# A change to a kernel

A Trainium2 kernel in Tile. Each change is traced through the code before it is run; then its result is given, and at the end why.

## The inputs

From the reference program:

~~~python
D_MODEL = 2048
BATCH = 1
SEQ = 256
DEPTH = 1
CHUNK = 64
Q_BLOCK = 128
ROPE_THETA = 500000.0
EPS = 1e-6
NEG_INF = -1e30
N_BRANCHES = 2
MLA_HEADS = 8
MLA_NOPE = 128
MLA_ROPE = 64
MLA_V = 128
MLA_Q_RANK = 512
MLA_KV_RANK = 256
DSA_HEADS = 8
DSA_KV_HEADS = 2
DSA_GROUP = DSA_HEADS // DSA_KV_HEADS
DSA_HEAD_DIM = 128
DSA_ROT = DSA_HEAD_DIM // 4
IDX_HEADS = 16
IDX_DIM = 64
IDX_ROT = IDX_DIM // 4
DSA_TOPK_MAX = 256
PEER_HEADS = 8
PEER_N_KEYS = 128
PEER_N_EXPERTS = PEER_N_KEYS * PEER_N_KEYS
PEER_KEY_DIM = 128
PEER_TOPK = 16
PEER_TOKEN_BLOCK = 128
IN_SIZES = (
    MLA_Q_RANK,
    MLA_KV_RANK,
    MLA_ROPE,
    DSA_HEADS * DSA_HEAD_DIM,
    DSA_KV_HEADS * DSA_HEAD_DIM,
    DSA_KV_HEADS * DSA_HEAD_DIM,
    IDX_HEADS * IDX_DIM,
    IDX_DIM,
    IDX_HEADS,
    N_BRANCHES * D_MODEL,
)
IN_WIDTH = sum(IN_SIZES)
D_MIX = D_MODEL
MLSTM_WIDTH = D_MIX // 2
MLSTM_HEADS = 4
MLSTM_HEAD_DIM = MLSTM_WIDTH // MLSTM_HEADS
MLSTM_CHUNK = 128
CONV_WIDTH = 4
def setup_inputs(seed=0):
    out = dict(first_inputs(seed))
    for name, value in second_inputs(seed + 1).items():
        if name != "x":
            out[name + "_2"] = value
    return out
def setup_inputs(seed=0):
    import zlib
    import numpy as np
    out = dict(_drawn_inputs(seed))
    spreads = {}
    factors = {}
    for name, (base, spread) in spreads.items():
        noise = np.random.default_rng([zlib.crc32(name.encode()), seed]).standard_normal(out[name].shape)
        drawn = base * np.exp(spread * noise) if base else spread * noise
        out[name] = __import__('jax').numpy.asarray(drawn.astype(out[name].dtype))
    for name, factor in factors.items():
        out[name] = (out[name] * factor).astype(out[name].dtype)
    return out
~~~

## The kernel

This version passes the check below. Parts that the changes do not touch are left out, as marked.

~~~python
from contextlib import ExitStack
import numpy as np
import concourse.bass as bass
import concourse.tile as tile
from concourse import mybir
dt = mybir.dt
F32, F32R, F16, U32, I32 = dt.float32, dt.float32r, dt.float16, dt.uint32, dt.int32
AF = mybir.ActivationFunctionType
OP = mybir.AluOpType
AX = mybir.AxisListType
P = 128
T = 256
TB = 2
D = 2048
KD = D // P
EPS = 1e-6
LOW = -3.0e38
class Ctx:
    def __init__(self, ctx, tc):
        self.tc, self.nc = tc, tc.nc
        nc = self.nc
        pool = lambda name, bufs, **kw: ctx.enter_context(tc.tile_pool(name=name, bufs=bufs, **kw))
        self.const = pool("const", 1)
        self.state = pool("state", 1)
        self.wp = pool("weights", 2)
        self.ps = pool("psum", 2, space=bass.MemoryType.PSUM)
        it = self.const.tile([P, P], F32, name="iota_f")
# ... lines 28 to 30 left out
        self.ident = self.const.tile([P, P], F32, name="ident")
        nc.vector.tensor_scalar(self.ident, it, 0.0, None, op0=OP.is_equal)
        self.iota = self.const.tile([P, P], F16, name="iota_h")
        nc.gpsimd.iota(self.iota, pattern=[[1, P]], base=0, channel_multiplier=0,
                       allow_small_or_imprecise_dtypes=True)
        self.half_pi = self.const.tile([P, 1], F32, name="half_pi")
        nc.vector.memset(self.half_pi, float(np.pi / 2))
        self.x = self.state.tile([P, TB, D], F32, name="x")
        self.sq = self.state.tile([P, TB, 4], F32, name="x_sq")
        self.bg = []
        self.late = []
    def defer(self, fn):
        self.late.append(fn)
    def flush(self):
        late, self.late = self.late, []
        for fn in late:
            fn()
    def load_x(self, src):
        for c in range(4):
            for tb in range(TB):
                cc = slice(c * 512, (c + 1) * 512)
                self.nc.sync.dma_start(self.x[:, tb, cc], src[tb * P:(tb + 1) * P, cc])
                self.square(tb, c)
    def square(self, tb, c):
        junk = self.wp.tile([P, 512], F32, name="junk", tag="two_a", bufs=2)
        self.nc.scalar.activation(junk, self.x[:, tb, c * 512:(c + 1) * 512], AF.Square,
                                  accum_out=self.sq[:, tb, c:c + 1])
    def add_x(self, tb, c, ps, last=True):
        xx = self.x[:, tb, c * 512:(c + 1) * 512]
        self.nc.vector.tensor_tensor(xx, xx, ps, op=OP.add)
        if last:
            self.square(tb, c)
    def rstd_x(self):
        ss = self.wp.tile([P, TB], F32, name="ss", bufs=2)
        self.nc.vector.tensor_reduce(ss, self.sq, AX.X, OP.add)
        return self.rsqrt(ss, 1.0 / D, TB)
    def step(self, n):
        idle = 0
        while n > 0 and idle < len(self.bg):
            lane = self.bg.pop(0)
            try:
                took = next(lane)
            except StopIteration:
                continue
            self.bg.append(lane)
            n -= took
            idle = 0 if took else idle + 1
    def lane(self):
        chain = []
        def run():
            while True:
                while not chain:
                    yield 0
                x = chain.pop(0)
                if x is None:
                    return
                yield from x
        self.bg.append(run())
        return chain
    def drain(self):
        while self.bg:
            self.step(1)
    def weights(self, src, n=D, pool=0):
        nc = self.nc
        raw = self.wp.tile([P, D], F32, name="w_raw", bufs=2)
        nc.sync.dma_start(raw[:, :n], src)
        hi = self.wp.tile([P, D], F32R, name="w_hi", bufs=2)
        lo = self.wp.tile([P, D], F32R, name="w_lo", bufs=2)
        nc.scalar.copy(hi[:, :n], raw[:, :n])
        if pool:
            nc.gpsimd.tensor_tensor(lo[:, n - pool:n], raw[:, n - pool:n], hi[:, n - pool:n].bitcast(F32), op=OP.subtract)
        m = n - pool
        nc.vector.tensor_tensor(lo[:, :m], raw[:, :m], hi[:, :m].bitcast(F32), op=OP.subtract)
        return hi, lo
    def mm3(self, out, ah, al, bh, bl, start, stop):
        mm = self.nc.tensor.matmul
        mm(out, lhsT=ah, rhs=bh, start=start, stop=False)
        mm(out, lhsT=ah, rhs=bl, start=False, stop=False)
        mm(out, lhsT=al, rhs=bh, start=False, stop=stop)
    def split(self, hi, lo, src):
        self.nc.scalar.copy(hi, src)
        self.nc.vector.tensor_tensor(lo, src, hi.bitcast(F32), op=OP.subtract)
    def rstd(self, src, n, name):
        nc = self.nc
        junk = self.wp.tile([P, D], F32, name="junk", tag="big", bufs=2)
        ss = self.wp.tile([P, 1], F32, name=name, tag="rs", bufs=2)
        nc.scalar.activation(junk[:, :n], src, AF.Square, accum_out=ss)
        return self.rsqrt(ss, 1.0 / n)
    def rsqrt(self, ss, scale, w=1, p=P):
        nc = self.nc
        new = lambda nm: self.wp.tile([P, w], F32, name=nm, tag=nm + str(w), bufs=2)[:p]
        m = new("rs_m")
        nc.vector.tensor_scalar(m, ss, scale, EPS, op0=OP.mult, op1=OP.add)
        r = new("rs_r")
        nc.scalar.activation(r, m, AF.Sqrt)
        nc.vector.reciprocal(r, r)
        q = new("rs_q")
        nc.vector.tensor_tensor(q, r, r, op=OP.mult)
        nc.vector.tensor_tensor(q, q, m, op=OP.mult)
        nc.vector.tensor_scalar(q, q, -0.5, 1.5, op0=OP.mult, op1=OP.add)
        o = new("rs_o")
        nc.vector.tensor_tensor(o, r, q, op=OP.mult)
        return o
    def hT(self):
        return (self.state.tile([P, KD, T], F32R, name="hT_hi"),
                self.state.tile([P, KD, T], F32R, name="hT_lo"))
    def norm_T(self, g):
        nc = self.nc
        gt = self.wp.tile([P, KD], F32, name="gain_col", bufs=1)
# ... lines 140 to 142 left out
        for c in range(4):
            n = [self.wp.tile([P, 512], F32, name="normed", tag="two_a", bufs=2) for _ in range(TB)]
            for tb in range(TB):
                nc.vector.tensor_scalar(n[tb], self.x[:, tb, c * 512:(c + 1) * 512], rs[:, tb:tb + 1], None, op0=OP.mult)
            for i in range(0, 4, 2):
                ps = self.ps.tile([P, 2, T], F32, name="ps_g", bufs=2)
# ... lines 149 to 157 left out
    def norm_x(self, gb, dst=None):
        rs = self.rstd_x()
        for c in range(4):
            for tb in range(TB):
                cc = slice(c * 512, (c + 1) * 512)
                o = self.x[:, tb, cc]
                self.nc.vector.scalar_tensor_tensor(o, o, rs[:, tb:tb + 1], gb[:, cc], op0=OP.mult, op1=OP.mult)
                if dst is None:
                    self.square(tb, c)
                else:
                    self.nc.sync.dma_start(dst[tb * P:(tb + 1) * P, cc], o)
SEL = 16
NH = 8
HK = NH * SEL
GS = 2.0 ** 15
def peer(K, g, wq, keys, u, v, g_out, dst=None, later=None):
# ... lines 174 to 176 left out
    rp = ctx.enter_context(K.tc.tile_pool(name="route", bufs=1))
    kt = rp.tile([P, keys.shape[1], P], F32, name="keysT", tag="acts", bufs=4)
    nc.gpsimd.dma_start(kt, keys)
    hh, hl = K.norm_T(g)
    i1T = rp.tile([P, T], F32, name="i1T")
    i2T = rp.tile([P, T], F16, name="i2T")
    gh = rp.tile([P, T], F16, name="g_hi")
    gl = rp.tile([P, T], F16, name="g_lo")
    iota16 = rp.tile([P, SEL], F32, name="iota16")
    nc.vector.tensor_copy(iota16, K.iota[:, :SEL])
    vals = rp.tile([P, TB, 2 * NH, SEL], F32, name="vals")
    idx = rp.tile([P, TB, 2 * NH, SEL], U32, name="idx")
    def top16(vals, idx, s):
        nc.vector.max(vals[:, 0:8], s)
        nc.vector.max_index(idx[:, 0:8], vals[:, 0:8], s)
        nc.vector.match_replace(s, vals[:, 0:8], s, LOW)
        nc.vector.max(vals[:, 8:16], s)
        nc.vector.max_index(idx[:, 8:16], vals[:, 8:16], s)
    def first_tops(S, hp):
        for tb in range(TB):
            top16(vals[:, tb, hp], idx[:, tb, hp], S[:, tb])
            yield 1.0
    def cols(ps, w):
        for k in range(KD):
            K.mm3(ps, w[0][:, k * P:(k + 1) * P], w[1][:, k * P:(k + 1) * P],
                  hh[:, k], hl[:, k], k == 0, k == KD - 1)
    chain = K.lane()
    def scores(q, qt):
        halves = 2 if split_heads else 1
        sp = [K.ps.tile([P, TB, P], F32, name="ps_g", bufs=2) for _ in range(halves)]
# ... lines 207 to 214 left out
        for h in range(halves):
            S = rp.tile([P, TB, P], F32, name="scores", bufs=2)
# ... lines 217 to 219 left out
    for q in range(nq):
        w = K.weights(wq[q], pool=512)
        ps = K.ps.tile([P, T], F32, name="ps_u", bufs=2)
        cols(ps, w)
        qt = rp.tile([P, T], F32, name="qT", bufs=2)
# ... lines 225 to 230 left out
    RECTS = ((0, 1, 16), (1, 3, 8), (4, 4, 4), (8, 8, 2))
    NC = sum(n * m for _, n, m in RECTS)
    def routing(tb):
# ... lines 234 to 238 left out
        cand = K.wp.tile([P, NH, NC], F32, name="cand", tag="big", bufs=2)
        o = 0
        for a0, n, m in RECTS:
            B = [P, NH, n, m]
# ... lines 243 to 247 left out
        tv = rp.tile([P, NH, SEL], F32, name="tv")
        ti = rp.tile([P, NH, SEL], U32, name="ti")
# ... lines 250 to 252 left out
        new = lambda name, d=F32: rp.tile([P, NH, SEL], d, name=name)
# ... lines 254 to 256 left out
        p_, m1, ms, m3 = new("pos"), new("m1"), new("ms"), new("m3")
# ... lines 258 to 262 left out
        v.tensor_scalar(m3, p_, 56.0, None, op0=OP.is_ge)
        v.tensor_tensor(ms, ms, m3, op=OP.add)
        v.scalar_tensor_tensor(m3, ms, 2.0, m1, op0=OP.mult, op1=OP.add)
# ... lines 266 to 273 left out
        sm = rp.tile([P, NH], F32, name="sm")
        v.tensor_reduce(sm, dif, AX.X, OP.add)
        v.reciprocal(sm, sm)
        G = dif
        v.tensor_tensor(G, dif, sm[:, :, None].to_broadcast([P, NH, SEL]), op=OP.mult)
        yield 1.2
        sel = []
        for half, pf in enumerate((p_, m1)):
            oh = K.wp.tile([P, NH, SEL, SEL], F32, name="oh", tag="big", bufs=2)
# ... lines 283 to 289 left out
        idx2 = rp.tile([P, 2, HK], F32, name="idx2")
        for half in range(2):
            v.tensor_reduce(idx2[:, half], sel[half].rearrange("p h k a -> p (h k) a"), AX.X, OP.add)
            yield 2.2
        ps = K.ps.tile([P, 4, P], F32, name="ps_g", bufs=2)
# ... lines 295 to 304 left out
    NJ = 64
    TG = 8
    st = {}
    def gates(r, on_pool):
        def prepare(t0):
            oh1 = K.wp.tile([P, TG, P], F16, name="oh1", tag="two_a", bufs=2)
# ... lines 311 to 313 left out
            oh2 = rp.tile([P, TG, NJ], F16, name="oh2", bufs=2)
# ... lines 315 to 317 left out
            rh = rp.tile([P, TG, NJ], F16, name="rh", bufs=2)
            rl = rp.tile([P, TG, NJ], F16, name="rl", bufs=2)
# ... lines 320 to 322 left out
        def use(t0, oh1, rh, rl):
            ps = K.ps.tile([P, TG, NJ], F32, name="ps_g", bufs=2)
# ... lines 325 to 354 left out
    for r in range(2):
        st.update(done=0, groups=0, A=[rp.tile([P, 16, T], F32, name="acts", tag="acts", bufs=4) for _ in range(4)])
        K.bg.append(gates(r, 8 if r else 5))
        for jp in range(NJ // 2):
            ps = K.ps.tile([P, 2, T], F32, name="ps_u", bufs=2)
# ... lines 360 to 365 left out
            if tg:
                tmp = K.wp.tile([P, 2, T], F32, name="act_tmp", tag="two_b", bufs=2)
# ... lines 368 to 375 left out
        for dh in range(2):
            acc = [[K.ps.tile([P, 512], F32, name="ps_v", bufs=4) for _ in range(2)] for _ in range(TB)]
            for jp in range(NJ // 2):
                wh, wl = K.weights(v[dh, r * NJ // 2 + jp])
                a = st["A"][jp // 8][:, (2 * jp) % 16:(2 * jp) % 16 + 2]
                ch = K.wp.tile([P, 2, T], F32R, name="coef_hi", tag="two_a", bufs=2)
                cl = K.wp.tile([P, 2, T], F32R, name="coef_lo", tag="two_b", bufs=2)
# ... lines 383 to 395 left out
    gb = rp.tile([P, D], F32, name="gain", tag="acts", bufs=4)
    nc.sync.dma_start(gb, bass.AP(tensor=g_out.tensor, offset=g_out.offset, ap=[[0, P], [1, D]]))
    K.norm_x(gb, dst)
    ctx.close()
NEG = -1.0e30
TWO_PI_SCALES = (2.0 ** 22, 2.0 ** 11, 1.0)
ROUND = 1.5 * 2.0 ** 23
def two_pi_parts(scale, n=4):
    from fractions import Fraction
    pi2 = Fraction(628318530717958647692528676655900576839433879875021, 10 ** 50)
    rest, parts = pi2 * Fraction(scale), []
    for _ in range(n):
# ... lines 408 to 415 left out
    return parts
def reduce_angle(K, r, n, scales=TWO_PI_SCALES):
    nc = K.nc
    for s in scales:
        nc.vector.tensor_scalar(n, r, 1.0 / (2.0 * np.pi * s), ROUND, op0=OP.mult, op1=OP.add)
        nc.vector.tensor_scalar(n, n, ROUND, None, op0=OP.subtract)
        for c in two_pi_parts(s):
            nc.vector.scalar_tensor_tensor(r, n, -c, r, op0=OP.mult, op1=OP.add)
        yield 2
    nc.vector.tensor_scalar(r, r, 3.1415925, -3.1415925, op0=OP.min, op1=OP.max)
def mix1(K, I):
    nc, tc, ctx = K.nc, K.tc, ExitStack()
    mp = ctx.enter_context(tc.tile_pool(name="mix1", bufs=1))
    wt = lambda shape, name, bufs=2, dtype=F32, tag=None: mp.tile(shape, dtype, name=name, tag=tag or name, bufs=bufs)
    b8 = lambda shape, name, dtype=F32: mp.tile(shape, dtype, name=name, tag="b8", bufs=5)
    ps_g = lambda shape: K.ps.tile(shape, F32, name="ps_g", bufs=2)
    ps_u = lambda shape: K.ps.tile(shape, F32, name="ps_u", bufs=2)
    ps_v = lambda shape: K.ps.tile(shape, F32, name="ps_v", bufs=4)
    perm = wt([P, 3, P], "perm", 1)
    nc.gpsimd.dma_start(perm, I["rope_perm"])
    inv = wt([P, 3], "inv", 1)
    nc.gpsimd.dma_start(inv, I["rope_inv"])
    posi = K.wp.tile([P, T], I32, name="posi", tag="two_a", bufs=2)
    pap = I["positions"]
    nc.gpsimd.dma_start(posi, bass.AP(tensor=pap.tensor, offset=pap.offset, ap=[[0, P], [1, T]]))
    gq = K.wp.tile([P, 512], F32, name="gq", tag="two_b", bufs=2)
    nc.gpsimd.dma_start(gq, bass.AP(tensor=I["mla_q_norm_g"].tensor, offset=I["mla_q_norm_g"].offset, ap=[[0, P], [1, 512]]))
    gkv = K.wp.tile([P, 256], F32, name="gkv", tag="two_b", bufs=2)
    nc.gpsimd.dma_start(gkv, bass.AP(tensor=I["mla_kv_norm_g"].tensor, offset=I["mla_kv_norm_g"].offset, ap=[[0, P], [1, 256]]))
    mask = wt([P, TB, T], "mask", 1)
    nc.vector.memset(mask, 0.0)
    nc.vector.memset(mask[0:64, 0, 64:P], NEG)
    nc.vector.memset(mask[0:64, 1, 192:T], NEG)
    hh, hl = K.norm_T(I["norm_mix_g"])
    cosF = wt([P, 3, T], "cosF", 1)
    sinF = wt([P, 3, T], "sinF", 1)
    def tables():
        pos = K.wp.tile([P, T], F32, name="pos", tag="two_a", bufs=2)
        nc.vector.tensor_copy(pos, posi)
        n = K.wp.tile([P, D], F32, name="ang_n", tag="big", bufs=2)[:, :3 * T].rearrange("p (k t) -> p k t", k=3)
        for k in range(3):
            nc.vector.tensor_scalar(cosF[:, k], pos, inv[:, k:k + 1], None, op0=OP.mult)
        yield 1
        yield from reduce_angle(K, cosF, n)
        nc.scalar.activation(sinF, cosF, AF.Sin)
        nc.vector.scalar_tensor_tensor(n, cosF, -1.0, cosF, op0=OP.mult, op1=OP.max)
        nc.scalar.activation(cosF, n, AF.Sin, bias=K.half_pi, scale=-1.0)
        yield 1
    def rows(src, n, kg, step=2):
        ps = [ps_v([P, 512]) for _ in range(TB)]
        for i in range(KD // kg):
            wh, wl = K.weights(src[i], kg * n)
            for kk in range(kg):
                k = i * kg + kk
                for tb in range(TB):
                    tt = slice(tb * P, (tb + 1) * P)
                    cc = slice(kk * n, (kk + 1) * n)
                    K.mm3(ps[tb][:, :n], hh[:, k, tt], hl[:, k, tt], wh[:, cc], wl[:, cc], k == 0, k == KD - 1)
            if i == 1:
                K.flush()
            K.step(step)
        return ps
    def cols(out, w, off, nk, bh, bl):
        for k in range(nk):
            cc = slice(off + k * P, off + (k + 1) * P)
            K.mm3(out, w[0][:, cc], w[1][:, cc], bh[:, k], bl[:, k], k == 0, k == nk - 1)
    def norm_rows(ps, n, g, dst):
        nk = n // P
        nms = []
        for tb in range(TB):
            r = K.rstd(ps[tb][:, :n], n, "rs")
            nm = K.wp.tile([P, 512], F32, name="normed", tag="two_a", bufs=2)[:, :n]
            nc.vector.scalar_tensor_tensor(nm, ps[tb][:, :n], r, g, op0=OP.mult, op1=OP.mult)
            nms.append(nm)
        def rest():
            for tb, nm in enumerate(nms):
                pt = ps_g([P, 4, P])
                for i in range(nk):
                    nc.tensor.transpose(pt[:, i], nm[:, i * P:(i + 1) * P], K.ident)
                K.split(dst[:, 0, :, tb * P:(tb + 1) * P], dst[:, 1, :, tb * P:(tb + 1) * P], pt[:, :nk])
        K.defer(rest)
    def rope(dst, ps, kind, then=None):
        raw = K.wp.tile([P, T], F32, name="rope_raw", tag="two_a", bufs=2)
        nc.scalar.copy(raw, ps)
        def rest():
            pp = ps_g([P, T])
            nc.tensor.matmul(pp, lhsT=perm[:, kind], rhs=raw, start=True, stop=True)
            m = wt([P, T], "rope_m", 3, tag="one")
            nc.vector.tensor_tensor(m, pp, sinF[:, kind], op=OP.mult)
            nc.gpsimd.tensor_tensor(raw, raw, cosF[:, kind], op=OP.mult)
            nc.vector.tensor_tensor(dst, raw, m, op=OP.add)
            if then:
                then()
# ... lines 509 to 515 left out
    ps = rows(I["in_kv"], 272, 4, 3)
# ... lines 517 to 519 left out
    ps = rows(I["in_dv"], 256, 8)
# ... lines 521 to 528 left out
    def in_t(i):
        w = K.weights(I["in_t"][i])
        ps = ps_u([P, T])
        cols(ps, w, 0, KD, hh, hl)
        K.flush()
        return ps
    def pads(dst, ps, kind):
        tmp = K.wp.tile([P, T], F32, name="pad_tmp", tag="two_a", bufs=2)
        def then():
            nc.scalar.copy(dst[0:64, 0], tmp[0:64])
            nc.scalar.copy(dst[64:P, 1], tmp[64:P])
        rope(tmp, ps, kind, then)
    pads(kpe, in_t(0), 0)
    qn = b8([P, 8, T], "q_nope")
    qp = K.wp.tile([P, 4, T], F32, name="q_pe", tag="big", bufs=2)
# ... lines 544 to 556 left out
        ps = ps_u([P, T])
# ... lines 558 to 570 left out
    def attention(dst, scores, V, scale, bias):
        for hp in range(4):
            pT = wt([P, 2, TB, T], "probsT", 1, tag="four")
            for tb in range(TB):
                n = (tb + 1) * P
                S = ps_v([P, 2, T])
# ... lines 577 to 579 left out
                e = K.wp.tile([P, 2, T], F32, name="probs", tag="two_b", bufs=2)
# ... lines 581 to 614 left out
    def mla_scores(S, h, tb, n):
        tt = slice(tb * P, (tb + 1) * P)
        nc.tensor.matmul(S, lhsT=qn[:, h, tt], rhs=kn[:, h, :n], start=True, stop=False)
        nc.tensor.matmul(S, lhsT=qp[:, h // 2, tt], rhs=kpe[:, h % 2, :n], start=False, stop=True)
# ... lines 619 to 624 left out
    iq = K.wp.tile([P, 8, T], F32, name="iq", tag="big", bufs=2)
# ... lines 626 to 631 left out
    sel = wt([P, TB, T], "sel", 1)
# ... lines 633 to 660 left out
    def dsa_scores(S, h, tb, n):
        nc.tensor.matmul(S, lhsT=dq[:, h, tb * P:(tb + 1) * P], rhs=dkT[:, h // 4, :n], start=True, stop=True)
# ... lines 663 to 667 left out
    def gate(i, dst):
        w = K.weights(I["in_gates"][i])
        ps = ps_u([P, T])
        cols(ps, w, 0, KD, hh, hl)
        nc.scalar.activation(dst, ps, AF.Sigmoid)
# ... lines 673 to 677 left out
    for src in (oa, ob):
# ... lines 679 to 685 left out
        ps = ps_v([P, 2, T])
# ... lines 687 to 697 left out
def out_proj(K, src, hh, hl, order=((0, 1, 2, 3),), per=1, ready=None):
    for c0 in range(0, 4, per):
        ps = [[K.ps.tile([P, 512], F32, name="ps_v", bufs=4) for _ in range(TB)] for _ in range(per)]
        for part, groups in enumerate(order):
# ... lines 702 to 717 left out
NB = 32
MH = 4
# ... lines 720 to 734 left out
def s5_prepare(K, I, dram):
    nc, v = K.nc, K.nc.vector
    prm = K.wp.tile([P, 64, NB], F32, name="s5_prm", tag="big", bufs=2)
# ... lines 738 to 741 left out
    br, bi = new(16).rearrange("p a b -> p (a b)"), new(16).rearrange("p a b -> p (a b)")
    nc.gpsimd.dma_start(prm[:, 3:35].rearrange("p a b -> p (a b)"), I["s5_b"])
    t, x, th, ar, ai, den, fr, fi, u = (new() for _ in range(9))
# ... lines 745 to 756 left out
    nc.scalar.activation(c, t, AF.Sin, bias=K.half_pi, scale=-1.0)
# ... lines 758 to 765 left out
    v.tensor_tensor(fr, ar, lr, op=OP.mult)
    v.tensor_tensor(t, ai, li, op=OP.mult)
    v.tensor_tensor(fr, fr, t, op=OP.add)
    v.tensor_tensor(fr, fr, den, op=OP.mult)
    v.tensor_tensor(fi, ai, lr, op=OP.mult)
    v.tensor_tensor(t, ar, li, op=OP.mult)
    v.tensor_tensor(fi, fi, t, op=OP.subtract)
    v.tensor_tensor(fi, fi, den, op=OP.mult)
    yield 3
    Z = K.wp.tile([P, 2, NB, 32], F32, name="s5_z", tag="big", bufs=2)
    v.memset(Z, 0.0)
    bc = lambda a: a[:, :, None].to_broadcast([P, NB, 16])
    b3 = lambda a: a.rearrange("p (b h) -> p b h", h=16)
    w1 = K.wp.tile([P, NB, 16], F32, name="s5_w1", tag="two_b", bufs=2)
    w2 = K.wp.tile([P, NB, 16], F32, name="s5_w2", tag="two_b", bufs=2)
    for part, (f1, f2, op) in enumerate(((fr, fi, OP.subtract), (fi, fr, OP.add))):
        v.tensor_tensor(w1, b3(br), bc(f1), op=OP.mult)
        v.tensor_tensor(w2, b3(bi), bc(f2), op=OP.mult)
        for g in range(2):
            h = slice(g * 64, (g + 1) * 64)
            v.tensor_tensor(Z[h, part, :, g * 16:(g + 1) * 16], w1[h], w2[h], op=op)
        yield 3
    for i in range(4):
        ps = K.ps.tile([P, 2, 2, P], F32, name="ps_g", bufs=2)
        for k in range(2):
            for part in range(2):
                nc.tensor.transpose(ps[:, k, part], Z[:, part, 8 * i + 4 * k:8 * i + 4 * k + 4].rearrange("p a b -> p (a b)"), K.ident)
        st = K.wp.tile([P, 2, 2, P], F32, name="s5_st", tag="two_b", bufs=2)
        nc.scalar.copy(st, ps)
        nc.gpsimd.dma_start(dram["bt"][:, i * 512:(i + 1) * 512], st.rearrange("p a b c -> p (a b c)"))
        yield 2
    nc.gpsimd.dma_start(dram["mag"], mag)
    v.tensor_copy(pw[0][0], c)
    v.tensor_copy(pw[0][1], s)
    for k in range(1, 8):
        (a, b), (a2, b2) = pw[k - 1], pw[k]
        v.tensor_tensor(t, b, b, op=OP.mult)
        v.tensor_tensor(a2, a, a, op=OP.mult)
        v.tensor_tensor(a2, a2, t, op=OP.subtract)
        v.scalar_tensor_tensor(b2, a, 2.0, b, op0=OP.mult, op1=OP.mult)
        v.tensor_tensor(t, a2, a2, op=OP.mult)
# ... lines 807 to 812 left out
    CH = 2
    g = nc.gpsimd
    for ch in range(NB // CH):
        bb = slice(ch * CH, (ch + 1) * CH)
        buf = K.wp.tile([P, 2, CH, 2, T], F32, name="s5_tab", tag="big", bufs=2)
# ... lines 818 to 820 left out
        for k in range(8):
            n = 2 ** k
            B = [P, CH, 2, n]
# ... lines 824 to 829 left out
def s5_dram(K, ctx):
    dp = ctx.enter_context(K.tc.tile_pool(name="s5_dram", bufs=1, space=bass.MemoryType.DRAM))
    return dict(bt=dp.tile([P, D], F32, name="s5_bt"), mag=dp.tile([P, NB], F32, name="s5_mag"),
                tab=dp.tile([NB, P, 2 * T], F32, name="s5_rot"))
def mix2(K, I, dram):
    nc, tc, ctx = K.nc, K.tc, ExitStack()
    v, act, pe, g = nc.vector, nc.scalar, nc.tensor, nc.gpsimd
    mp = ctx.enter_context(tc.tile_pool(name="mix2", bufs=1))
    wt = lambda shape, name, bufs=1, dtype=F32, tag=None: mp.tile(shape, dtype, name=name, tag=tag or name, bufs=bufs)
    ps_g = lambda shape: K.ps.tile(shape, F32, name="ps_g", bufs=2)
    ps_u = lambda shape: K.ps.tile(shape, F32, name="ps_u", bufs=2)
    ps_v = lambda shape: K.ps.tile(shape, F32, name="ps_v", bufs=4)
    hh, hl = K.norm_T(I["norm1_g"])
    def load(shape, name, src, tag=None):
        t = wt(shape, name, tag=tag) if tag != "big" else K.wp.tile(shape, F32, name=name, tag="big", bufs=2)
        nc.gpsimd.dma_start(t, src)
        return t
    bt = load([P, 8, 2, P], "bt", dram["bt"].rearrange("p (a b c) -> p a b c", a=8, b=2), "big")
    ct = load([P, NB, 2, 32], "ct", I["s5_c"], "big")
    glu = load([P, 8, 2, P], "glu", I["s5_glu"])
    mag = load([P, NB], "mag", dram["mag"])
    dd = load([P, 8], "s5_dd", I["s5_d"])
    cw = load([P, 16, 4], "conv_w", I["conv_w"])
    ng = load([P, 8], "ml_g", I["mlstm_norm_g"])
    bg_ap = I["b_gates"]
    bgt = load([P, 8], "b_gates", bass.AP(tensor=bg_ap.tensor, offset=bg_ap.offset, ap=[[0, P], [1, 8]]))
    maskT = wt([P, P], "maskT")
    v.tensor_scalar(maskT, K.diff, 0.0, NEG, op0=OP.is_lt, op1=OP.mult)
    def in_cols(src):
        w = K.weights(src)
        ps = ps_u([P, T])
        for k in range(KD):
            cc = slice(k * P, (k + 1) * P)
            K.mm3(ps, w[0][:, cc], w[1][:, cc], hh[:, k], hl[:, k], k == 0, k == KD - 1)
        return ps
    uT = wt([P, 8, T], "uT")
# ... lines 866 to 868 left out
    def s5_in(b):
        i, q = divmod(b, 4)
        tab = wt([P, 2, T], "rot", 3)
        nc.sync.dma_start(tab, dram["tab"][b].rearrange("p (c t) -> p c t", c=2))
        rots[b] = cb, sb = [tab[:, k:k + 1].to_broadcast([P, 2, T]) for k in range(2)]
        rows = slice(32 * q, 32 * q + 32)
        px = ps_v([P, 2, T])
        for part in range(2):
            pe.matmul(px[:, part], lhsT=bt[rows, i, part], rhs=uT[rows, i], start=True, stop=True,
                      tile_position=(32 * q, 0))
        m1, m2 = wt([P, 2, T], "m1", 2), wt([P, 2, T], "m2", 2)
        v.tensor_tensor(m1, px, cb, op=OP.mult)
        v.tensor_tensor(m2, px, sb, op=OP.mult)
        X[b] = xt = K.wp.tile([P, 2, T], F32, name="s5_xt", tag="two_a", bufs=2)
        g.tensor_tensor(xt[:, 0], m1[:, 0], m2[:, 1], op=OP.add)
        g.tensor_tensor(xt[:, 1], m2[:, 0], m1[:, 1], op=OP.subtract)
    def s5_scan(b):
        xt = X.pop(b)
        cb, sb = rots.pop(b)
        mb = mag[:, b:b + 1].to_broadcast([P, T])
        st = wt([P, 2, T], "m1", 2)
        for part in range(2):
            v.tensor_tensor_scan(st[:, part], mb, xt[:, part], 0.0, op0=OP.mult, op1=OP.add)
        m3 = wt([P, 2, T], "m2", 2)
        m4 = K.wp.tile([P, 2, T], F32, name="s5_m4", tag="two_a", bufs=2)
        g.tensor_tensor(m3, st, cb, op=OP.mult)
        g.tensor_tensor(m4, st, sb, op=OP.mult)
        S[b] = m3, m4
    def s5_out(b):
        i, q = divmod(b, 4)
        rows = slice(32 * q, 32 * q + 32)
        m3, m4 = S.pop(b)
        s = K.wp.tile([P, 2, T], F32, name="s5_s", tag="two_b", bufs=2)
        v.tensor_tensor(s[:, 0], m3[:, 0], m4[:, 1], op=OP.add)
        v.tensor_tensor(s[:, 1], m3[:, 1], m4[:, 0], op=OP.subtract)
        if q == 0:
            Y[i] = ps_v([P, T])
        return lambda: s5_y(b, s)
    def s5_y(b, s):
        i, q = divmod(b, 4)
        rows = slice(32 * q, 32 * q + 32)
        for part in range(2):
            pe.matmul(Y[i][rows], lhsT=ct[:, b, part], rhs=s[:, part], start=part == 0, stop=part == 1,
                      tile_position=(0, 32 * q))
        if q < 3:
            return None
        yy = wt([P, T], "s5y", 2)
        v.scalar_tensor_tensor(yy, uT[:, i], dd[:, i:i + 1], Y.pop(i), op0=OP.mult, op1=OP.add)
        act.activation(yy, yy, AF.Gelu)
        return lambda: s5_glu(i, yy)
    def s5_glu(i, yy):
        ab = ps_g([P, 2, T])
        for part in range(2):
            pe.matmul(ab[:, part], lhsT=glu[:, i, part], rhs=yy, start=True, stop=True)
        sg = wt([P, T], "s5sg", 2)
        act.activation(sg, ab[:, 1], AF.Sigmoid)
        v.tensor_tensor(ys[:, i], sg, ab[:, 0], op=OP.mult)
    def s5():
        todo = []
        for n in range(NB + 2):
            while n < NB and n // 4 >= have["u"]:
                yield 0
            todo = [f for f in [fn() for fn in todo] if f]
            if n < NB:
                s5_in(n)
            if 1 <= n <= NB:
                s5_scan(n - 1)
            if n >= 2:
                todo.append(s5_out(n - 2))
            yield 3.4
        while todo:
            todo = [f for f in [fn() for fn in todo] if f]
            yield 0.5
    K.bg.append(s5())
    for i in range(8):
        act.copy(uT[:, i], in_cols(I["in2_u"][i]))
        have["u"] = i + 1
        K.step(3.4)
    va = wt([P, TB, MH, 257], "v_aug")
    v.memset(va[:, :, :, 256:257], 1.0)
    gate = wt([P, TB, 8], "gate")
    sel = wt([4, MH, P], "sel")
    v.tensor_copy(sel, K.ident[0:4, 0:4, None].to_broadcast([4, MH, P]))
    R = {}
    for c in range(3):
        ps = [ps_u([P, 512]) for _ in range(TB)]
        for i in range(4):
            wh, wl = K.weights(I["in2_v"][c * 4 + i], 4 * 344)
            for kk in range(4):
                k = 4 * i + kk
                cc = slice(kk * 344, (kk + 1) * 344)
                for tb in range(TB):
                    tt = slice(tb * P, (tb + 1) * P)
                    K.mm3(ps[tb][:, :344], hh[:, k, tt], hl[:, k, tt], wh[:, cc], wl[:, cc], k == 0, k == KD - 1)
            K.step(2.3)
        for tb in range(TB):
            a = c * 344
            while a < min((c + 1) * 344, 1024):
                h, o = divmod(a, 256)
                n = min(256 - o, (c + 1) * 344 - a)
                act.copy(va[:, tb, h, o:o + n], ps[tb][:, a - c * 344:a - c * 344 + n])
                a += n
            if c == 2:
# ... lines 972 to 976 left out
        ps = ps_g([4, 2, T])
# ... lines 978 to 1030 left out
    def conv(dst, ps, i):
        y = wt([P, T], "conv_y", 2, tag="s5y")
        act.activation(y, ps, AF.Copy, scale=cw[:, i, 3:4])
        for j in range(3):
            n = 3 - j
            v.scalar_tensor_tensor(y[:, n:], ps[:, :T - n], cw[:, i, j:j + 1], y[:, n:], op0=OP.mult, op1=OP.add)
        act.activation(dst, y, AF.Silu)
    def head(h):
# ... lines 1039 to 1050 left out
        W = wt([P, 2, P], "W", 2, tag="m2")
# ... lines 1052 to 1060 left out
        st = ps_g([P, 2, P])
# ... lines 1062 to 1093 left out
    def heads():
        for h in range(MH):
            while ready["h"] <= h:
                yield 0
            yield from head(h)
    K.bg.append(heads())
    for i in range(8):
        act.activation(so[:, i], in_cols(I["in2_o"][i]), AF.Sigmoid)
        K.step(3.4)
    for h in range(MH):
        for i in range(4):
            dst = (qT if i < 2 else kT)[:, 2 * h + i % 2]
            conv(dst, in_cols(I["in2_qk"][4 * h + i]), 4 * h + i)
            K.step(3.4)
        ready["h"] = h + 1
    ch, cl = K.hT()
    def before(part):
        if part == 1:
            K.drain()
        src, k = (ys, 8) if part == 0 else (so, 0)
        for q in range(0, 8, 4):
            K.split(ch[:, k + q:k + q + 4], cl[:, k + q:k + q + 4], src[:, q:q + 4])
    out_proj(K, I["w_out_2"], ch, cl, ((2, 3), (0, 1)), 2, before)
    ctx.close()
def _ws(w):
    d, c = w.shape
    return np.ascontiguousarray(w.reshape(d // 128, 128, c // 128, 128).transpose(2, 1, 0, 3)).reshape(c // 128, 128, d)
def _rows(w, kg):
    d, n = w.shape
    return np.ascontiguousarray(w.reshape(d // (128 * kg), kg, 128, n).transpose(0, 2, 1, 3)).reshape(-1, 128, kg * n)
def _chunks(w, n, kg):
    return np.concatenate([_rows(w[:, i:i + n], kg) for i in range(0, w.shape[1], n)])
def rope_constants():
    f = 500000.0 ** (-(np.arange(32) * 2.0) / 64)
    perm = np.zeros((128, 3, 128), np.float32)
    inv = np.zeros((128, 3), np.float32)
    for kind, (block, rot) in enumerate(((64, 64), (128, 32), (64, 16))):
        half = rot // 2
        for p in range(128):
            i = p % block
            if i < rot:
                inv[p, kind] = f[(i % half) * (32 // half)]
                if i < half:
                    perm[p + half, kind, p] = -1.0
                else:
                    perm[p - half, kind, p] = 1.0
    return perm, inv
def layout1(a):
    o = {}
    w = np.asarray(a["w_in"])[0]
    cut = lambda s, n: w[:, s:s + n]
    o["in_cq"] = _rows(cut(0, 512), 4)
    o["in_kv"] = _rows(np.concatenate([cut(512, 256), cut(3456, 16)], 1), 4)
    o["in_dv"] = _rows(cut(2112, 256), 8)
    o["in_t"] = _ws(np.concatenate([cut(768, 64), cut(768, 64), cut(3392, 64), cut(3392, 64), cut(2368, 1024),
                                    cut(1856, 256), cut(832, 1024)], 1))
    o["in_gates"] = _ws(cut(3472, 4096))
    uq = np.asarray(a["mla_w_uq"])[0]
    uq = np.concatenate([uq[:, :, :128].reshape(512, 1024), uq[:, :, 128:].reshape(512, 512)], 1)
    o["uq"] = np.ascontiguousarray(_ws(uq).reshape(3, 4, 128, 512).transpose(0, 2, 1, 3)).reshape(3, 128, 2048)
    uk = np.asarray(a["mla_w_uk"])[0].reshape(256, 1024)
    o["uk"] = np.ascontiguousarray(_ws(uk).transpose(1, 0, 2)).reshape(128, 2048)
    o["uv"] = _rows(np.asarray(a["mla_w_uv"])[0].reshape(256, 1024), 2)[0]
    wa, wb = _ws(np.asarray(a["w_branch_a"])[0]), _ws(np.asarray(a["w_branch_b"])[0])
    o["w_ab"] = np.concatenate([wa, wb], 2)
    o["w_out"] = _chunks(np.asarray(a["w_out"])[0], 512, 4)
    for n in ("mla_q_norm_g", "mla_kv_norm_g"):
        o[n] = np.ascontiguousarray(np.asarray(a[n])[0])
    o["positions"] = np.ascontiguousarray(np.asarray(a["positions"]))
    o["rope_perm"], o["rope_inv"] = rope_constants()
    return o
def layout2(a):
    o = {}
    get = lambda n: np.asarray(a[n])[0]
    w = get("w_in_2")
    q, k, v, og, gt, u = (w[:, s:e] for s, e in ((0, 1024), (1024, 2048), (2048, 3072), (3072, 4096), (4096, 4104), (4104, 5128)))
    o["in2_u"] = _ws(u)
    o["in2_v"] = _chunks(np.concatenate([v, gt], 1), 344, 4)
    o["in2_o"] = _ws(og)
    order = lambda x, y: np.concatenate([c for h in range(4) for c in (x[:, 256 * h:256 * h + 256], y[:, 256 * h:256 * h + 256])], 1)
    o["in2_qk"] = _ws(order(q, k))
    cw = get("conv_qk_w_2")
    o["conv_w"] = np.ascontiguousarray(order(cw[:, :1024], cw[:, 1024:]).reshape(4, 16, 128).transpose(2, 1, 0))
    o["b_gates"] = np.ascontiguousarray(get("b_gates_2"))
    o["mlstm_norm_g"] = np.ascontiguousarray(get("mlstm_norm_g_2").reshape(8, 128).T)
    st = lambda x: x.reshape(32, 128).T
    o["s5_lam"] = np.ascontiguousarray(np.stack([st(get("s5_lambda_re_2")), st(get("s5_lambda_im_2")),
                                                 st(np.repeat(get("s5_log_dt_2")[:, None], 64, 1))], 1))
    sb = lambda x: x.reshape(32, 128, 16).transpose(1, 0, 2).reshape(128, 512)
    o["s5_b"] = np.ascontiguousarray(np.concatenate([sb(get("s5_b_re_2")), sb(get("s5_b_im_2"))], 1))
    c = np.zeros((2, 64, 32, 2, 2, 16), np.float32)
    for part, n in enumerate(("s5_c_re_2", "s5_c_im_2")):
        x = get(n).reshape(32, 2, 16, 64)
        for g in range(2):
            c[g, :, :, part, g, :] = x[:, g].transpose(2, 0, 1)
    o["s5_c"] = c.reshape(128, 32, 2, 32)
    o["s5_d"] = np.ascontiguousarray(get("s5_d_2").reshape(8, 128).T)
    x = get("s5_glu_w_2").reshape(8, 8, 16, 2, 16)
    gl = np.zeros((8, 16, 8, 2, 8, 16), np.float32)
    for g in range(8):
        gl[g, :, :, :, g, :] = x[:, g].transpose(1, 0, 2, 3)
    o["s5_glu"] = gl.reshape(128, 8, 2, 128)
    o["w_out_2"] = _chunks(get("w_out_2"), 512, 4)
    return o
def layout_peer(wq, keys, u, v):
    wq = np.asarray(wq)[0].reshape(2048, -1)
    k = np.asarray(keys)[0]
    if k.ndim == 4:
        k = np.ascontiguousarray(k.transpose(1, 3, 0, 2)).reshape(128, 8, 128)
    else:
        k = np.ascontiguousarray(k.transpose(2, 0, 1))
    u = np.ascontiguousarray(np.asarray(u)[0].reshape(128, 128, 16, 128).transpose(1, 3, 2, 0)).reshape(128, 128, 2048)
    v = np.ascontiguousarray(np.asarray(v)[0].reshape(128, 64, 2, 2, 1024).transpose(3, 1, 0, 2, 4)).reshape(2, 64, 128, 2048)
    return _ws(wq), k, u, v
def layout(a):
    o = layout1(a)
    o.update(layout2(a))
    o["x"] = np.ascontiguousarray(np.asarray(a["x"])[0])
    o["p1_q"], o["p1_k"], o["p1_u"], o["p1_v"] = layout_peer(a["peer_w_q"], a["peer_sub_keys"], a["peer_u"], a["peer_v"])
    o["p2_q"], o["p2_k"], o["p2_u"], o["p2_v"] = layout_peer(a["peer_wq_2"], a["peer_subkeys_2"], a["peer_u_2"], a["peer_v_2"])
    for n, m in (("norm_mix_g", "norm_mix_g"), ("norm_ffn_g", "norm_ffn_g"), ("norm1_g", "norm1_g_2"), ("norm2_g", "norm2_g_2")):
        o[n] = np.ascontiguousarray(np.asarray(a[m])[0].reshape(16, 128).T)
    o["norm_final_g"] = np.ascontiguousarray(np.asarray(a["norm_final_g"]))
    o["final_g"] = np.ascontiguousarray(np.asarray(a["final_g_2"]))
    return o
def program(tc, I, out):
    with ExitStack() as ctx:
        K = Ctx(ctx, tc)
        K.load_x(I["x"])
        dram = s5_dram(K, ctx)
        mix1(K, I)
        peer(K, I["norm_ffn_g"], I["p1_q"], I["p1_k"], I["p1_u"], I["p1_v"], I["norm_final_g"],
             later=s5_prepare(K, I, dram))
        mix2(K, I, dram)
        peer(K, I["norm2_g"], I["p2_q"], I["p2_k"], I["p2_u"], I["p2_v"], I["final_g"], dst=out)
def kernel(**inputs):
    import concourse.bacc as bacc
    from concourse.bass_utils import run_bass_kernel_spmd
    arrays = layout(inputs)
    nc = bacc.Bacc("TRN2", target_bir_lowering=False, num_devices=1)
    I = {n: nc.dram_tensor("in_" + n, a.shape, dt.from_np(a.dtype), kind="ExternalInput").ap() for n, a in arrays.items()}
    out = nc.dram_tensor("out", (T, D), F32, kind="ExternalOutput").ap()
    with tile.TileContext(nc) as tc:
        program(tc, I, out)
    r = run_bass_kernel_spmd(nc, [{"in_" + n: a for n, a in arrays.items()}], core_ids=[0])
    return r.results[0]["out"].reshape(1, T, D)
~~~

## The check

Each version is built for the chip and then run in the instruction-level simulator with its race detector on. The run must end, and the outputs must be finite and agree with the reference within bounds. A version can fail by a data race, a semaphore race, a deadlock, NaN or inf, wrong values, a read of memory that it has not written, or a refusal by the build. The simulator fills memory that was never written with NaN and refuses most reads of bytes that still belong to an earlier tile. Tile gives a tile its slot at its first write; tiles of one tag take their slots in the order in which the code first writes them, while other ready work may be reordered; a deadlock over slots is found when the kernel is built.

## Change 1, to the kernel above

~~~diff
--- before.py
+++ after.py
@@ -39,6 +39,7 @@
         self.sq = self.state.tile([P, TB, 4], F32, name="x_sq")
         self.bg = []
         self.late = []
+        self.credit = 0.0
     def defer(self, fn):
         self.late.append(fn)
     def flush(self):
@@ -52,7 +53,7 @@
                 self.nc.sync.dma_start(self.x[:, tb, cc], src[tb * P:(tb + 1) * P, cc])
                 self.square(tb, c)
     def square(self, tb, c):
-        junk = self.wp.tile([P, 512], F32, name="junk", tag="two_a", bufs=2)
+        junk = self.ps.tile([P, 512], F32, name="ps_u", bufs=2)
         self.nc.scalar.activation(junk, self.x[:, tb, c * 512:(c + 1) * 512], AF.Square,
                                   accum_out=self.sq[:, tb, c:c + 1])
     def add_x(self, tb, c, ps, last=True):
@@ -65,15 +66,16 @@
         self.nc.vector.tensor_reduce(ss, self.sq, AX.X, OP.add)
         return self.rsqrt(ss, 1.0 / D, TB)
     def step(self, n):
+        self.credit = min(self.credit, 0.0) + n
         idle = 0
-        while n > 0 and idle < len(self.bg):
+        while self.credit > 0 and idle < len(self.bg):
             lane = self.bg.pop(0)
             try:
                 took = next(lane)
             except StopIteration:
                 continue
             self.bg.append(lane)
-            n -= took
+            self.credit -= took
             idle = 0 if took else idle + 1
     def lane(self):
         chain = []
@@ -89,6 +91,7 @@
         return chain
     def drain(self):
         while self.bg:
+            self.credit = 0.0
             self.step(1)
     def weights(self, src, n=D, pool=0):
         nc = self.nc
@@ -433,11 +436,14 @@
     ps_v = lambda shape: K.ps.tile(shape, F32, name="ps_v", bufs=4)
     perm = wt([P, 3, P], "perm", 1)
     nc.gpsimd.dma_start(perm, I["rope_perm"])
-    inv = wt([P, 3], "inv", 1)
+    NF = 33
+    fsel = K.wp.tile([NF, 3, P], F32, name="rope_sel", tag="big", bufs=2)
+    nc.gpsimd.dma_start(fsel, I["rope_sel"])
+    inv = wt([NF, 1], "inv", 1)
     nc.gpsimd.dma_start(inv, I["rope_inv"])
-    posi = K.wp.tile([P, T], I32, name="posi", tag="two_a", bufs=2)
+    posi = K.wp.tile([NF, T], I32, name="posi", tag="two_a", bufs=2)
     pap = I["positions"]
-    nc.gpsimd.dma_start(posi, bass.AP(tensor=pap.tensor, offset=pap.offset, ap=[[0, P], [1, T]]))
+    nc.gpsimd.dma_start(posi, bass.AP(tensor=pap.tensor, offset=pap.offset, ap=[[0, NF], [1, T]]))
     gq = K.wp.tile([P, 512], F32, name="gq", tag="two_b", bufs=2)
     nc.gpsimd.dma_start(gq, bass.AP(tensor=I["mla_q_norm_g"].tensor, offset=I["mla_q_norm_g"].offset, ap=[[0, P], [1, 512]]))
     gkv = K.wp.tile([P, 256], F32, name="gkv", tag="two_b", bufs=2)
@@ -450,17 +456,22 @@
     cosF = wt([P, 3, T], "cosF", 1)
     sinF = wt([P, 3, T], "sinF", 1)
     def tables():
-        pos = K.wp.tile([P, T], F32, name="pos", tag="two_a", bufs=2)
-        nc.vector.tensor_copy(pos, posi)
-        n = K.wp.tile([P, D], F32, name="ang_n", tag="big", bufs=2)[:, :3 * T].rearrange("p (k t) -> p k t", k=3)
-        for k in range(3):
-            nc.vector.tensor_scalar(cosF[:, k], pos, inv[:, k:k + 1], None, op0=OP.mult)
-        yield 1
-        yield from reduce_angle(K, cosF, n)
-        nc.scalar.activation(sinF, cosF, AF.Sin)
-        nc.vector.scalar_tensor_tensor(n, cosF, -1.0, cosF, op0=OP.mult, op1=OP.max)
-        nc.scalar.activation(cosF, n, AF.Sin, bias=K.half_pi, scale=-1.0)
-        yield 1
+        buf = K.wp.tile([NF, 4, T], F32, name="angles", tag="big", bufs=2)
+        r, n, c, s = (buf[:, k] for k in range(4))
+        nc.vector.tensor_copy(r, posi)
+        nc.vector.tensor_scalar(r, r, inv, None, op0=OP.mult)
+        yield from reduce_angle(K, r, n)
+        nc.scalar.activation(s, r, AF.Sin)
+        nc.vector.scalar_tensor_tensor(n, r, -1.0, r, op0=OP.mult, op1=OP.max)
+        nc.scalar.activation(c, n, AF.Sin, bias=K.half_pi[0:NF], scale=-1.0)
+        yield 2
+        for kind in range(3):
+            ps = ps_g([P, 2, T])
+            for k, src in enumerate((c, s)):
+                nc.tensor.matmul(ps[:, k], lhsT=fsel[:, kind], rhs=src, start=True, stop=True)
+            nc.scalar.copy(cosF[:, kind], ps[:, 0])
+            nc.scalar.copy(sinF[:, kind], ps[:, 1])
+            yield 1
     def rows(src, n, kg, step=2):
         ps = [ps_v([P, 512]) for _ in range(TB)]
         for i in range(KD // kg):
@@ -776,24 +787,29 @@
     v.memset(Z, 0.0)
     bc = lambda a: a[:, :, None].to_broadcast([P, NB, 16])
     b3 = lambda a: a.rearrange("p (b h) -> p b h", h=16)
-    w1 = K.wp.tile([P, NB, 16], F32, name="s5_w1", tag="two_b", bufs=2)
-    w2 = K.wp.tile([P, NB, 16], F32, name="s5_w2", tag="two_b", bufs=2)
-    for part, (f1, f2, op) in enumerate(((fr, fi, OP.subtract), (fi, fr, OP.add))):
-        v.tensor_tensor(w1, b3(br), bc(f1), op=OP.mult)
-        v.tensor_tensor(w2, b3(bi), bc(f2), op=OP.mult)
-        for g in range(2):
-            h = slice(g * 64, (g + 1) * 64)
-            v.tensor_tensor(Z[h, part, :, g * 16:(g + 1) * 16], w1[h], w2[h], op=op)
-        yield 3
+    half = [slice(0, 64), slice(64, P)]
+    zz = lambda part, k: Z[half[k], part, :, k * 16:(k + 1) * 16]
+    yield 3
+    for part, x_, f, op in ((1, bi, fi, None), (0, br, fr, OP.subtract)):
+        for k in range(2):
+            v.tensor_tensor(zz(part, k), b3(x_)[half[k]], bc(f)[half[k]], op=OP.mult)
+            if op:
+                v.tensor_tensor(zz(0, k), zz(0, k), zz(1, k), op=op)
+        yield 2
+    v.tensor_tensor(b3(bi), b3(bi), bc(fr), op=OP.mult)
+    for k in range(2):
+        v.tensor_tensor(zz(1, k), b3(br)[half[k]], bc(fi)[half[k]], op=OP.mult)
+        v.tensor_tensor(zz(1, k), zz(1, k), b3(bi)[half[k]], op=OP.add)
+    for _ in range(4):
+        yield 1.5
     for i in range(4):
         ps = K.ps.tile([P, 2, 2, P], F32, name="ps_g", bufs=2)
-        for k in range(2):
-            for part in range(2):
-                nc.tensor.transpose(ps[:, k, part], Z[:, part, 8 * i + 4 * k:8 * i + 4 * k + 4].rearrange("p a b -> p (a b)"), K.ident)
-        st = K.wp.tile([P, 2, 2, P], F32, name="s5_st", tag="two_b", bufs=2)
-        nc.scalar.copy(st, ps)
-        nc.gpsimd.dma_start(dram["bt"][:, i * 512:(i + 1) * 512], st.rearrange("p a b c -> p (a b c)"))
-        yield 2
+        for part in range(2):
+            for k in range(2):
+                nc.tensor.transpose(ps[:, part, k], Z[:, part, 8 * i + 4 * k:8 * i + 4 * k + 4].rearrange("p a b -> p (a b)"), K.ident)
+        nc.scalar.copy(Z[:, :, 8 * i:8 * i + 8].rearrange("p c a b -> p c (a b)"), ps.rearrange("p c k n -> p c (k n)"))
+        yield 1.5
+    nc.gpsimd.dma_start(dram["bt"], Z.rearrange("p c a b -> p (c a b)"))
     nc.gpsimd.dma_start(dram["mag"], mag)
     v.tensor_copy(pw[0][0], c)
     v.tensor_copy(pw[0][1], s)
@@ -844,7 +860,7 @@
         t = wt(shape, name, tag=tag) if tag != "big" else K.wp.tile(shape, F32, name=name, tag="big", bufs=2)
         nc.gpsimd.dma_start(t, src)
         return t
-    bt = load([P, 8, 2, P], "bt", dram["bt"].rearrange("p (a b c) -> p a b c", a=8, b=2), "big")
+    bt = load([P, 2, 8, P], "bt", dram["bt"].rearrange("p (a b c) -> p a b c", a=2, b=8), "big")
     ct = load([P, NB, 2, 32], "ct", I["s5_c"], "big")
     glu = load([P, 8, 2, P], "glu", I["s5_glu"])
     mag = load([P, NB], "mag", dram["mag"])
@@ -874,7 +890,7 @@
         rows = slice(32 * q, 32 * q + 32)
         px = ps_v([P, 2, T])
         for part in range(2):
-            pe.matmul(px[:, part], lhsT=bt[rows, i, part], rhs=uT[rows, i], start=True, stop=True,
+            pe.matmul(px[:, part], lhsT=bt[rows, part, i], rhs=uT[rows, i], start=True, stop=True,
                       tile_position=(32 * q, 0))
         m1, m2 = wt([P, 2, T], "m1", 2), wt([P, 2, T], "m2", 2)
         v.tensor_tensor(m1, px, cb, op=OP.mult)
@@ -899,8 +915,8 @@
         rows = slice(32 * q, 32 * q + 32)
         m3, m4 = S.pop(b)
         s = K.wp.tile([P, 2, T], F32, name="s5_s", tag="two_b", bufs=2)
-        v.tensor_tensor(s[:, 0], m3[:, 0], m4[:, 1], op=OP.add)
-        v.tensor_tensor(s[:, 1], m3[:, 1], m4[:, 0], op=OP.subtract)
+        g.tensor_tensor(s[:, 0], m3[:, 0], m4[:, 1], op=OP.add)
+        g.tensor_tensor(s[:, 1], m3[:, 1], m4[:, 0], op=OP.subtract)
         if q == 0:
             Y[i] = ps_v([P, T])
         return lambda: s5_y(b, s)
@@ -935,7 +951,7 @@
                 s5_scan(n - 1)
             if n >= 2:
                 todo.append(s5_out(n - 2))
-            yield 3.4
+            yield 2.0
         while todo:
             todo = [f for f in [fn() for fn in todo] if f]
             yield 0.5
@@ -943,7 +959,7 @@
     for i in range(8):
         act.copy(uT[:, i], in_cols(I["in2_u"][i]))
         have["u"] = i + 1
-        K.step(3.4)
+        K.step(2.8)
     va = wt([P, TB, MH, 257], "v_aug")
     v.memset(va[:, :, :, 256:257], 1.0)
     gate = wt([P, TB, 8], "gate")
@@ -960,7 +976,7 @@
                 for tb in range(TB):
                     tt = slice(tb * P, (tb + 1) * P)
                     K.mm3(ps[tb][:, :344], hh[:, k, tt], hl[:, k, tt], wh[:, cc], wl[:, cc], k == 0, k == KD - 1)
-            K.step(2.3)
+            K.step(2.0)
         for tb in range(TB):
             a = c * 344
             while a < min((c + 1) * 344, 1024):
@@ -1099,12 +1115,12 @@
     K.bg.append(heads())
     for i in range(8):
         act.activation(so[:, i], in_cols(I["in2_o"][i]), AF.Sigmoid)
-        K.step(3.4)
+        K.step(2.8)
     for h in range(MH):
         for i in range(4):
             dst = (qT if i < 2 else kT)[:, 2 * h + i % 2]
             conv(dst, in_cols(I["in2_qk"][4 * h + i]), 4 * h + i)
-            K.step(3.4)
+            K.step(2.8)
         ready["h"] = h + 1
     ch, cl = K.hT()
     def before(part):
@@ -1124,20 +1140,23 @@
 def _chunks(w, n, kg):
     return np.concatenate([_rows(w[:, i:i + n], kg) for i in range(0, w.shape[1], n)])
 def rope_constants():
-    f = 500000.0 ** (-(np.arange(32) * 2.0) / 64)
+    inv = np.zeros((33, 1), np.float32)
+    inv[:32, 0] = 500000.0 ** (-(np.arange(32) * 2.0) / 64)
     perm = np.zeros((128, 3, 128), np.float32)
-    inv = np.zeros((128, 3), np.float32)
+    sel = np.zeros((33, 3, 128), np.float32)
     for kind, (block, rot) in enumerate(((64, 64), (128, 32), (64, 16))):
         half = rot // 2
         for p in range(128):
             i = p % block
-            if i < rot:
-                inv[p, kind] = f[(i % half) * (32 // half)]
-                if i < half:
-                    perm[p + half, kind, p] = -1.0
-                else:
-                    perm[p - half, kind, p] = 1.0
-    return perm, inv
+            if i >= rot:
+                sel[32, kind, p] = 1.0
+                continue
+            sel[(i % half) * (32 // half), kind, p] = 1.0
+            if i < half:
+                perm[p + half, kind, p] = -1.0
+            else:
+                perm[p - half, kind, p] = 1.0
+    return perm, inv, sel
 def layout1(a):
     o = {}
     w = np.asarray(a["w_in"])[0]
@@ -1160,7 +1179,7 @@
     for n in ("mla_q_norm_g", "mla_kv_norm_g"):
         o[n] = np.ascontiguousarray(np.asarray(a[n])[0])
     o["positions"] = np.ascontiguousarray(np.asarray(a["positions"]))
-    o["rope_perm"], o["rope_inv"] = rope_constants()
+    o["rope_perm"], o["rope_inv"], o["rope_sel"] = rope_constants()
     return o
 def layout2(a):
     o = {}
~~~

### Trace

1. Hunks in order.
 - `__init__`, `step`, `drain`: a carried `self.credit`.
 - `square`: `junk` moves from `two_a` (SBUF) to PSUM tag `ps_u`.
 - `mix1`: `fsel` [33,3,128] in `big`, `inv` [33,1], `posi` [33,256].
 - `tables`: `buf` [33,4,256] in `big`, then six matmuls through `ps_g` into `cosF`/`sinF`.
 - `s5_prepare`: `w1`, `w2`, `st` leave `two_b`; `Z` is built in place, transposed, written back and sent out by one DMA.
 - `mix2`: `bt` becomes [P,2,8,P], indexed `bt[rows, part, i]`; `s` moves from VectorE to GpSimd; yields and steps shrink.
 - `rope_constants`, `layout1`: a new `rope_sel`.

2. Is `junk` in PSUM legal? [P,512] fp32 is 2048 bytes, one bank. ScalarE may write 4-byte dtypes there (the Trainium skill, PSUM). The tag keeps 2 slots, so the total stays 2+2+4 = 8 banks. `accum_out` still lands in SBUF `self.sq`. Nobody reads `junk`, so it is released after its own write. Could a `ps_u` holder starve it? The `c` loop of `mix2` holds both slots, but calls only `K.step`, and no printed lane calls `square`. Nothing blocks it.

3. Does `step` still make progress? `self.credit = min(self.credit, 0.0) + n`: debt is bounded by one yield, and each call adds n. `drain` resets to 0 and then gives 1, so every pass advances a lane. Some call may now do nothing, so every consumer with no drain in front of it needs a count.

4. First consumer with no printed drain in front of it: `cosF`/`sinF` in `rope`. The new `tables` yields 2,2,2 (`reduce_angle`), 2, then 1,1,1: 11 in all. The start of the lane and the first `rows` call fall in lines 509 to 515, left out. The printed `rows(I["in_kv"], 272, 4, 3)` has 4 trips of 3 = 12, and `in_dv` 2 trips of 2 = 4, both before `pads(kpe, in_t(0), 0)`. Given sole use of those steps, 16 covers 11 even without the hidden call.

5. Can `big` (2 slots) deadlock in `mix1`? `fsel` takes slot 0 and `buf` slot 1, both until the kind 2 matmuls. `rstd` in `norm_rows` also wants `big` for its `junk`. If `norm_rows` is emitted between, its `junk` waits for those matmuls. They need `buf`, `fsel` and `ps_g`; the `ps_g` tiles are freed by the ScalarE copies into `cosF`/`sinF`. None of these reads a result of `norm_rows`. If the first `rows` gives 4 trips of 2, the lane stands after the `Sin` piece; trip 0 of `in_kv` gives 3 and emits all three kinds, before `K.flush()` at `i == 1` emits the transposes' `pt`. So the `ps_g` order also has the kinds first. Ready work may overtake the waiting activation; no cycle.

6. `posi` in `two_a` is held across `norm_T`, which wants two `normed` tiles per trip. The transposes of `n[0]` need only two `ps_g` tiles, so one free slot can be reused, though lines 149 to 157 are left out. The release of `posi` got easier: its reader writes `buf` in `big`, not another `two_a` tile.

7. Rope values. Frequencies sit in rows 0..31, with row 32 = 0. Kind 0: half 32, index i%32, 0..31. Kind 1: half 16, times 2, up to 30. Kind 2: half 8, times 4, up to 28. Each column of `sel` has exactly one 1; unrotated p select row 32, angle 0, giving sin 0 and cos 1, as before. `ps` [P,2,256] fp32 fills one bank. The second `start=True` clears bits, not data, and each group is one matmul, so the first half survives. Operands start at partition 0 and `K.half_pi[0:NF]` matches 33 rows. `I["rope_sel"]` comes from `layout1`, through `arrays`. Every buffer is written before its read: `r` by the copy, `n` by `reduce_angle`, `s` and `c` by `Sin`.

8. `Z` arithmetic. Part 1 first: `zz(1,k)` = bi·fi. Part 0: br·fr, minus `zz(1,k)`. Then bi becomes bi·fr, `zz(1,k)` becomes br·fi, plus bi. Both match the old formulas. All operands of one op start at the same partition, 0 or 64, so no two-quadrant VectorE input arises. No later printed line reads `bi`; lines 807 to 829 are partly left out. The rest of `Z` is covered by `v.memset(Z, 0.0)`.

9. Does the write-back clobber input? Trip i transposes blocks 8i..8i+7 of both parts and then copies over exactly `Z[:, :, 8 * i:8 * i + 8]`: trip 0 blocks 0-7, trip 2 16-23, trip 3 24-31. Source and destination are both [P,2,256]. The copy depends on the transposes through `ps`, so they have read first. Layout is part·1024 + (2i+k)·128 + n; the load with a=2, b=8 gives `bt[rows, part, i]` with i = b//4. The old indexing was (2i+k, part), and the reader was swapped too. `Z` is 2048 elements per partition, the width of `dram["bt"]`. The one DMA follows the last copy, and Tile tracks both ends.

10. `s` on GpSimd: `m3`, `m4`, `s` are all SBUF, so no PSUM operand. GpSimd to GpSimd order between cores is not given by the queue, but partitions match and Tile adds the waits. Slots: `m4(n-1)` in `two_a` needs `m4(n-2)` or `xt(n-1)` freed; after `xt(n)` takes the slot of `xt(n-1)`, it waits for `s(n-2)`, later in code on the same engine. Is that a cycle? `s(n-2)` needs only finished `m3`, `m4` and a `two_b` slot freed by `s5_y`, so it is ready and may be ordered ahead. `m3(n-1)` likewise takes the `m2` slot freed by `xt(n)` or `s(n-2)`. `xt(n)` itself waits for scan n-1, whose `st` takes the other `m1` slot without `xt(n)`. It closes.

11. An undrained consumer: `before(0)` splits `ys`, and only part 1 drains. `s5` costs 34·2.0 = 68 plus about two tails of 0.5. Steps: 8·2.8 = 22.4 (12 iterations, n ≤ 11, never gated by `have["u"]`), 12·2.0 brings 46.4 (24), 8·2.8 brings 68.8. Thus, given sole use of those steps, the 34 iterations and both tails end about with the `in2_o` loop, ahead of 16 more steps of 2.8. `heads` waits on `ready["h"]` until four of those. A lane appended in lines 978 to 1030 is unseen, but 44.8 units of slack remain. `ys` is complete, and `W` (tag `m2`) no longer meets `s5`.

12. Weighing: no fault found. `peer`'s use of `step` with `gates` and `later` is mostly left out and remains the main uncertainty. The riskiest new access is the `before(0)` read of `ys` under shared credit, likely closed by the 68.8 against 68 count with `yield 2.0` plus 16 further steps. Next is `big` in `mix1`, closed by the kind matmuls needing nothing from `norm_rows`. The forecast is a pass.

Verdict before the run: it passes the check (chance of passing: 82 in 100).

### Result

The version passed the check.

## Why change 1 passed

A near version read memory that it had not written, or went out of bounds:

~~~text
RuntimeError: Attempt to read data for sbuf tensor ys_22106 (id: 2045) accessed memory that's potentially conflicting with
  - acts_14938 (line 359, 
~~~

From that version to this one:

~~~diff
--- before.py
+++ after.py
@@ -952,5 +952,5 @@
             if n >= 2:
                 todo.append(s5_out(n - 2))
-            yield 2.7
+            yield 2.0
         while todo:
             todo = [f for f in [fn() for fn in todo] if f]
~~~

The place most likely to break is `before(0)`. It runs `K.split(ch[...], cl[...], src[:, q:q + 4])` with `src` = `ys`, while `K.drain()` runs only at `part == 1`. So no line makes the `s5` lane finish first. Only the step budget does, and `self.credit` now carries every overrun as debt.

The steps give 22.4 + 24 = 46.4, then 68.8 after the `in2_o` loop, and 113.6 in all. At `yield 2.0` the last `s5_glu` needs 34·2.0 + 0.5 = 68.5, so `s5`, if it ran alone, would be done before the `in2_qk` loop. There `heads()` joins once `ready["h"]` is 1, after four steps, and takes turns.

At `yield 2.7` it needs 92.3, which would leave 23.5 after 68.8 if it ran alone. The four steps before `heads` joins give at most 11.2, and at least 12.3 must come from shared turns. In the near run this did not suffice: the message says a read of `ys` touched memory still belonging to `acts`, so part of `ys` had no write before it. The message does not name the reader; that `K.split` is the only printed read of `ys`. The rule that decides comes from the code (the `drain` position and the credit) and from the checker's refusal of stale bytes. On a chip such a read would likely return old bytes; not run.

The trace in hindsight. The forecast was right. Step 11 picks the undrained read of `ys`, but its count of 68.8 against the lane's cost, which recounts to 68.5 up to the last `s5_glu`, holds only for `s5` running alone.

Step 11 is false in "44.8 units of slack remain". The 16 steps do sum to 44.8, but only the first four, 11.2, precede `heads`; the other 33.6 are shared. The near version, needing 92.3 of a total of 113.6, failed although that sum fits.

Steps 4, 5, 6 and 11 rest partly on left-out lines: the first `rows` call, `norm_T` and a possible further lane. Step 10 rests on ready work being reordered. The pass settles the slot doubts of steps 5 and 10 for the build.

To carry over. When a change reprices a background lane or starts carrying its overrun as debt, find each read of the lane's output that comes before a drain. Count the lane's total cost, together with what the other lanes take in their turns, against the steps before that read.
